# A change to a kernel

A Trainium2 kernel in raw Bass. Each change is traced through the code before it is run; then its result is given, and at the end why.

## The inputs

From the reference program:

~~~python
D_MODEL = 1024
BATCH = 1
SEQ = 1024
DEPTH = 1
DEC_BATCH = 1
DEC_SEQ = 64
PAST_LEN = 512
CHUNK = 64
Q_BLOCK = 128
D_LRU = 1024
N_LRU_HEADS = 8
LRU_HEAD = D_LRU // N_LRU_HEADS
CONV_W = 4
LRU_C = 8.0
N_HEADS = 8
N_KV_HEADS = 2
HEAD_DIM = 128
GROUP = N_HEADS // N_KV_HEADS
D_ATT = N_HEADS * HEAD_DIM
KV_DIM = N_KV_HEADS * HEAD_DIM
N_IDX_HEADS = 8
IDX_DIM = 64
TOPK_MAX = 256
D_MIX = D_LRU + D_ATT
IN_SPLITS = (D_LRU, D_LRU, D_ATT, KV_DIM, KV_DIM, D_ATT, N_IDX_HEADS * IDX_DIM, IDX_DIM, N_IDX_HEADS)
IN_OFFSETS = (1024, 2048, 3072, 3328, 3584, 4608, 5120, 5184)
D_IN = 5192
EPS = 1e-6
kernel_name = "hybrid_rglru_dsa_stream_step"
_drawn_inputs = setup_inputs
def setup_inputs(seed: int = 0) -> dict:
    key = jax.random.key(seed)
    ks = jax.random.split(key, 24)
    f32 = jnp.float32
    nrm = lambda k, s, sc: jax.random.normal(k, s, f32) * sc
    u = jax.random.uniform(ks[20], (DEPTH, D_LRU), f32, 0.9, 0.999)
    p = u ** (1.0 / LRU_C)
    lru_lambda = jnp.log(p) - jnp.log1p(-p)
    return {
        "x_prompt": nrm(ks[0], (BATCH, SEQ, D_MODEL), 1.0),
        "x_sample": nrm(ks[1], (DEC_BATCH, DEC_SEQ, D_MODEL), 1.0),
        "c_prompt": nrm(ks[2], (BATCH, D_MODEL), 1.0),
        "c_sample": nrm(ks[3], (DEC_BATCH, D_MODEL), 1.0),
        "cache_k": nrm(ks[4], (DEPTH, DEC_BATCH, PAST_LEN, N_KV_HEADS, HEAD_DIM), 1.0),
        "cache_v": nrm(ks[5], (DEPTH, DEC_BATCH, PAST_LEN, N_KV_HEADS, HEAD_DIM), 1.0),
        "cache_idx_k": nrm(ks[6], (DEPTH, DEC_BATCH, PAST_LEN, IDX_DIM), 1.0),
        "state_lru_h": nrm(ks[7], (DEPTH, DEC_BATCH, D_LRU), 0.5),
        "state_conv": nrm(ks[8], (DEPTH, DEC_BATCH, CONV_W - 1, D_LRU), 1.0),
        "w_mod": nrm(ks[9], (DEPTH, D_MODEL, 3 * D_MODEL), 0.5 * D_MODEL ** -0.5),
        "b_mod": nrm(ks[10], (DEPTH, 3 * D_MODEL), 0.02),
        "g_norm": 1.0 + nrm(ks[11], (DEPTH, D_MODEL), 0.02),
        "w_in": nrm(ks[12], (DEPTH, D_MODEL, D_IN), D_MODEL ** -0.5),
        "conv_w": nrm(ks[13], (DEPTH, CONV_W, D_LRU), CONV_W ** -0.5),
        "conv_b": nrm(ks[14], (DEPTH, D_LRU), 0.02),
        "w_r": nrm(ks[15], (DEPTH, N_LRU_HEADS, LRU_HEAD, LRU_HEAD), LRU_HEAD ** -0.5),
        "b_r": nrm(ks[16], (DEPTH, N_LRU_HEADS, LRU_HEAD), 0.02),
        "w_i": nrm(ks[17], (DEPTH, N_LRU_HEADS, LRU_HEAD, LRU_HEAD), LRU_HEAD ** -0.5),
        "b_i": nrm(ks[18], (DEPTH, N_LRU_HEADS, LRU_HEAD), 0.02),
        "lru_lambda": lru_lambda,
        "g_a": 1.0 + nrm(ks[19], (DEPTH, D_LRU), 0.02),
        "g_b": 1.0 + nrm(ks[21], (DEPTH, D_ATT), 0.02),
        "w_out": nrm(ks[22], (DEPTH, D_MIX, D_MODEL), D_MIX ** -0.5),
        "g_final": 1.0 + nrm(ks[23], (D_MODEL,), 0.02),
    }
def setup_inputs(seed=0):
    import zlib
    import numpy as np
    out = dict(_drawn_inputs(seed))
    spreads = {}
    factors = {'g_norm': 2.771, 'b_r': 8.0, 'b_i': 7.042, 'g_a': 8.0, 'g_b': 8.0, 'g_final': 2.902}
    for name, (base, spread) in spreads.items():
        noise = np.random.default_rng([zlib.crc32(name.encode()), seed]).standard_normal(out[name].shape)
        drawn = base * np.exp(spread * noise) if base else spread * noise
        out[name] = __import__('jax').numpy.asarray(drawn.astype(out[name].dtype))
    for name, factor in factors.items():
        out[name] = (out[name] * factor).astype(out[name].dtype)
    return out
~~~

## The kernel

This version passes the check below. Parts that the changes do not touch are left out, as marked.

~~~python
import concourse.bass as bass
import concourse.mybir as mybir
import numpy as np
from concourse.alu_op_type import AluOpType as ALU
F32 = mybir.dt.float32
F32R = mybir.dt.float32r
BF16 = mybir.dt.bfloat16
ACT = mybir.ActivationFunctionType
P = 128
D = 1024
KT = D // P
T_PROMPT = 1024
T_SAMPLE = 64
S0 = T_PROMPT + 4
TP = S0 + T_SAMPLE
NCH = 3
CH = TP // NCH
# ... lines 18 to 29 left out
NT = 9
ROUND_ONE_TILES = (7, 6, 5, 4, 3, 2)
XA, ZA, QQ, KK, VV, ZB, IQ, IK = 0, 1024, 2048, 3072, 3328, 3584, 4608, 5120
V_SHIFT, V_SCALE, V_GATE, V_GN, V_CW, V_CB, V_LAM, V_BR, V_BI, V_GA, V_GB, V_H0, V_SC, V_DECAY, NVEC = (
    0, 8, 16, 24, 32, 64, 72, 80, 88, 96, 104, 112, 120, 144, 160)
J_IQ, J_Q, J_K, J_V, J_LRU, J_ZB, J_END = 1, 5, 13, 15, 17, 33, 41
S_LRU, S_ZB = 17, 49
SETS_PER_STEP = 4
def tile_at(i):
    return (i * P, P) if i < NT - 1 else (S0, T_SAMPLE)
# ... lines 40 to 125 left out
TURN_BANK_USERS = [step for step in attention_order() if step[0] in ("turn", "row")]
def turn_bank(kind, n):
    return 4 + TURN_BANK_USERS.index((kind, n)) % 2
# ... lines 129 to 142 stand in the diff
LAST_ROUNDS = 3
FIRST_TILES = (7, 6)
FIRST_ROUNDS = (7, 7, 7, 6, 6, 6)
# ... lines 146 to 150 left out
def build(nc, a):
    def sem(name):
        return nc.alloc_semaphore(name)
    base = (nc.sbuf_base + 31) // 32 * 32
    def at(name, shape, dt, off):
        return nc.alloc_sbuf_tensor_at(name, shape, dt, offset=off)
    def nbytes(shape, dt):
        n = 2 if dt == BF16 else 4
        for s in shape[1:]:
            n *= s
        return (n + 31) // 32 * 32
    class Zone:
        def __init__(self, start):
            self.start = self.end = start
        def take(self, name, shape, dt):
            t = at(name, shape, dt, self.end)
            self.end += nbytes(shape, dt)
            assert self.end <= nc.sbuf_usable_end, (name, self.end)
            return t
    keep = Zone(base)
    ident = keep.take("ident", [P, P], F32)
    ones = keep.take("ones", [P, P], F32)
    vec = keep.take("vec", [P, NVEC], F32)
    mod = keep.take("mod", [P, 16, 2], F32)
    shiftscale = keep.take("shiftscale", [P, KT, 2], F32)
    gate_cols = keep.take("gate_cols", [P, KT, 2], F32)
    silc = keep.take("silc", [P, KT, 2], F32)
# ... lines 178 to 180 left out
    soft = keep.take("soft", [P, 4, KT], F32)
# ... lines 182 to 185 left out
    rstd = keep.take("rstd", [P, 3, NT], F32)
# ... lines 187 to 189 left out
    held = soft[:, 0, 0:1]
    lasts = keep.take("lasts", [P, 8, 8], F32)
    lasts_t = keep.take("lasts_t", [64, P], F32)
    hsq = keep.take("hsq", [P, TP], F32)
    zone_scores = keep.end
    scores = keep.take("scores", [P, SCORES], F32)
    zone_h = keep.end
    zh = Zone(zone_h)
# ... lines 198 to 207 stand in the diff
    zone_wsplit = zw.end
    w_hi = zw.take("w_hi", [P, 2, KT, P], F32R)
    w_lo = zw.take("w_lo", [P, 2, KT, P], F32R)
    zone_s = zw.end
    zs = Zone(zone_s)
    stage = zs.take("stage", [P, 2, TP], F32)
    zone_x = zs.end
    z = Zone(zone_x)
    x_in = z.take("x_in", [P, NT, D], F32)
    x_t = z.take("x_t", [P, KT, TP], F32)
    vrows = z.take("vrows", [P, 2, P], F32)
    z = Zone(zone_x)
    iq_parts = z.take("iq_parts", [P, NH, TP], F32R)
# ... lines 221 to 227 left out
    padded = z.take("padded", [P, TP + 4], F32)
    conv = z.take("conv", [P, TP], F32)
    conv_hi = z.take("conv_hi", [P, TP], F32R)
    conv_lo = z.take("conv_lo", [P, TP], F32R)
    gate_r = z.take("gate_r", [P, TP], F32)
    gate_i = z.take("gate_i", [P, TP], F32)
    decay_t = z.take("decay_t", [P, TP], F32)
    tanh_t = z.take("tanh_t", [P, TP], F32)
    mult = z.take("mult", [P, TP], F32)
    hidden = z.take("hidden", [P, TP], F32)
    silu_z = z.take("silu_z", [P, TP], F32)
    y_a = z.take("y_a", [P, TP], F32)
# ... lines 240 to 268 left out
    probs_a = z.take("probs_a", [P, 4, D], F32)
    o_norm = z.take("o_norm", [P, 512], F32)
    probs_c = at("probs_c", [P, 8, 2 * P], F32, zone_scores)
    probs_b = at("probs_b", [P, 4, D], F32, zone_wsplit)
    z = Zone(zone_h)
    woa_hi = z.take("woa_hi", [P, KT, D], F32R)
    woa_lo = z.take("woa_lo", [P, KT, D], F32R)
    zone_pt = z.end
    pt_hi = z.take("pt_hi", [P, 2, 512], F32R)
    wo_raw = at("wo_raw", [P, 2, D], F32, zone_w)
    z = Zone(zone_x)
    wob_hi = z.take("wob_hi", [P, KT, D], F32R)
    wob_raw = at("wob_raw", [P, KT, D], F32, z.end)
    wob_lo = z.take("wob_lo", [P, KT, D], F32R)
    gf_rows = z.take("gf_rows", [P, D], F32)
    z = Zone(zone_bias + nbytes([P, bias_at(2)], BF16))
    acc = [z.take("acc0", [P, D], F32), z.take("acc1", [P, D], F32), at("acc2", [P, D], F32, zone_pt)]
    x_res = at("x_res", [P, 2, D], F32, zone_w)
    y_fin = at("y_fin", [P, 2, D], F32, zone_s)
# ... lines 288 to 291 left out
    gate_rows = z.take("gate_rows", [P, 2, D], F32)
    y_raw = z.take("y_raw", [P, 2, KT, P], F32)
    ps = nc.alloc_psum_tensor("ps", [P, 8, 512], F32)
    q_s = nc.dram_tensor("q_scratch", [NH, P, TP], F32, kind="Internal").ap()
    k_s = nc.dram_tensor("k_scratch", [NKV, P, TP], F32, kind="Internal").ap()
    zb_s = nc.dram_tensor("zb_scratch", [NH, P, TP], F32, kind="Internal").ap()
    y_s = nc.dram_tensor("y_scratch", [2, KT, P, TP], F32, kind="Internal").ap()
    w_in = a["w_in"].rearrange("l (k p) n -> p (l k) n", p=P)
    w_mod = a["w_mod"].rearrange("l (p k) n -> p (l k) n", k=KT)
    w_out = a["w_out"].rearrange("l (k p) n -> (l k) p n", p=P)
    def f32(ap):
        return ap.bitcast(F32)
    def row_slice(ap, i):
        p, s = ap
        return p[i * P:(i + 1) * P] if i < NT - 1 else s
    x_rows = (a["x_prompt"].rearrange("b t d -> (b t) d"), a["x_sample"].rearrange("b t d -> (b t) d"))
    y_rows = (a["y_prompt"].rearrange("b t d -> (b t) d"), a["y_sample"].rearrange("b t d -> (b t) d"))
# ... lines 309 to 315 stand in the diff
    set_ready = sem("set_ready")
    set_read = sem("set_read")
    const_done = sem("const_done")
    const_zero = sem("const_zero")
    vec_t = sem("vec_t")
    vec_done = sem("vec_done")
    init_done = sem("init_done")
    silc_done = sem("silc_done")
# ... lines 324 to 332 stand in the diff
    mod_ready = sem("mod_ready")
    mod_step = sem("mod_step")
    h_full = sem("h_full")
    h_hi_done = sem("h_hi_done")
    h_lo_done = sem("h_lo_done")
    h_lo_pool = sem("h_lo_pool")
    soft_act = sem("soft_act")
# ... lines 340 to 440 left out
    with block:
        @block.sync
        def _(sp):
            def load_w(j, col, width=P):
                if not isinstance(j, int) or j >= 2:
                    sp.wait_ge(w_lo_done, j - 1)
                slot = load_w.slot
                load_w.slot = 1 - slot
                sp.dma_start(w_raw[:, slot, :, 0:width], w_in[:, :, bass.ds(col, width)]).then_inc(w_landed[slot], 16)
            load_w.slot = 0
            def rows(r0, n, ap, tile=0):
# ... lines 452 to 462 stand in the diff
            rows(V_CB, 8, a["conv_b"].rearrange("l (r c) -> (l r) c", c=P))
            rows(V_LAM, 8, a["lru_lambda"].rearrange("l (r c) -> (l r) c", c=P))
# ... lines 465 to 468 left out
            rows(V_H0, 8, a["state_lru_h"].rearrange("l b (r c) -> (l b r) c", c=P))
            rows(0, 24, a["state_conv"].rearrange("l b j (r c) -> (l b j r) c", c=P), 1)
# ... lines 471 to 484 stand in the diff
                        "l b (s p) d -> p (l b s) d", p=P)).then_inc(cik_in, 16)
            sp.wait_ge(ik_read, 2)
# ... lines 487 to 490 left out
            load_w(J_Q, QQ)
            load_w(J_Q + 1, QQ + P)
# ... lines 493 to 495 left out
            with sp.Fori(0, 4) as i:
                for u in range(2):
                    load_w(i * 2 + (J_Q + 2 + u), i * (2 * P) + (QQ + P * (2 + u)))
# ... lines 499 to 504 left out
            for m in range(4):
                j = J_K + m
                if m < 2:
                    load_w(j + 2, KK + P * (m + 2))
                    sp.wait_ge(set_read, 3 * j + 3)
                    sp.dma_start(k_s[m], stage[:, j % 2, :]).then_inc(staged[j % 2], 16)
                else:
                    load_w(j + 2, XA if m == 2 else ZA)
# ... lines 513 to 526 left out
            def load_gate_block(i):
                if not isinstance(i, int) or i > 0:
                    sp.wait_ge(gate_ready, i)
                sp.dma_start(wg_raw[:, :, :], w_mod[:, :, bass.ds(i * P + 2 * D, P)]).then_inc(wg_in, 16)
# ... lines 531 to 552 left out
            def load_keys():
                sp.wait_ge(v_lo_done, 2)
                for g in range(NKV):
                    sp.dma_start(k_raw[:, g, 0:T_PROMPT], k_s[g, :, 0:T_PROMPT]).then_inc(k_in, 16)
                    sp.dma_start(k_raw[:, g, T_PROMPT + PAST:], k_s[g, :, S0:]).then_inc(k_in, 16)
# ... lines 558 to 671 left out
            sp.dma_start(gf_rows[:, :], a["g_final"].rearrange("(b d) -> b d", b=1).broadcast_to([P, D])).then_inc(gf_in, 16)
# ... lines 673 to 692 left out
        def _(pool):
            pool.memset(ident[:, :], 0.0).then_inc(const_zero, 1)
            pool.wait_ge(const_zero, 1)
            pool.affine_select(out=ident[:, :], in_=ident[:, :], compare_op=ALU.not_equal, fill=1.0, base=0,
                               pattern=[[-1, P]], channel_multiplier=1).then_inc(const_done, 1)
            pool.memset(ones[:, :], 1.0).then_inc(const_done, 1)
            pool.memset(x_t[:, :, T_PROMPT:S0], 0.0).then_inc(const_done, 1)
            pool.memset(hsq[:, :], 0.0).then_inc(hsq_step, 1)
            def split_w(j, slot, width=P):
                pool.wait_ge(w_hi_done, j + 1)
                pool.tensor_tensor(w_lo[:, slot, :, 0:width], w_raw[:, slot, :, 0:width],
                                   f32(w_hi[:, slot, :, 0:width]), ALU.subtract).then_inc(w_lo_done, 1)
            split_w(0, 0, 72)
            split_w(1, 1)
            for k in POOL_LOW:
                pool.wait_ge(h_hi_done, k + 1)
                pool.tensor_tensor(h_lo[:, k, :], x_t[:, k, :], f32(h_hi[:, k, :]), ALU.subtract).then_inc(h_lo_pool, 1)
# ... lines 710 to 712 left out
            for u, (i, h, p_) in enumerate(INDEX_UNITS):
# ... lines 714 to 726 left out
                else:
                    pool.tensor_tensor(r, r, weights, ALU.mult).then_inc(pool_added, 1)
                    pool.wait_ge(pool_added, 2 * v + 1)
                    pool.tensor_tensor(out, out, r, ALU.add).then_inc(pool_added, 1)
# ... lines 731 to 736 left out
            def split_gates(i):
                pool.wait_ge(gw_hi_done, i + 1)
                pool.tensor_tensor(gw_lo[:, :, :], gw_raw[:, :, :], f32(gw_hi[:, :, :]), ALU.subtract).then_inc(gw_lo_done, 1)
            def split_conv(i):
                pool.wait_ge(conv_hi_done, i + 1)
                pool.tensor_tensor(conv_lo[:, :], conv[:, :], f32(conv_hi[:, :]), ALU.subtract).then_inc(conv_lo_done, 1)
# ... lines 743 to 745 left out
            def square_hidden(i):
# ... lines 747 to 749 left out
                pool.tensor_tensor(hsq[:, :], hsq[:, :], mult[:, :], ALU.add).then_inc(hsq_step, 1)
# ... lines 751 to 763 left out
            def scale_zb(m):
                slot = (J_ZB + m) % 2
                pool.wait_ge(set_read, 3 * (S_ZB + m) + 3 if m else 3 * (S_ZB - 2) + 3)
                pool.tensor_tensor(stage[:, slot, :], stage[:, slot, :],
                                   vec[:, V_GB + m:V_GB + m + 1].broadcast_to([P, TP]), ALU.mult).then_inc(zb_scaled, 1)
            def split_q(p_):
# ... lines 770 to 773 left out
                pool.tensor_tensor(q_lo[:, heads, 0:rows_], q_raw[:, heads, 0:rows_], f32(q_hi[:, heads, 0:rows_]),
                                   ALU.subtract).then_inc(q_lo_done, 1)
# ... lines 776 to 779 left out
            for m in range(1, KT):
# ... lines 781 to 783 left out
                if m == 3:
                    pool.wait_ge(v_hi_done, 2)
                    pool.tensor_tensor(v_lo[:, 0:12, :], v_raw[:, 0:12, :], f32(v_hi[:, 0:12, :]),
                                       ALU.subtract).then_inc(v_lo_done, 1)
                    pool.tensor_tensor(v_lo[0:T_SAMPLE, 12, :], v_raw[0:T_SAMPLE, 12, :],
                                       f32(v_hi[0:T_SAMPLE, 12, :]), ALU.subtract).then_inc(v_lo_done, 1)
                if m == 5:
                    pool.wait_ge(k_hi_done, 1)
                    pool.tensor_tensor(k_lo[:, 0, :], k_raw[:, 0, :], f32(k_hi[:, 0, :]), ALU.subtract).then_inc(k_lo_done, 1)
                if m == 6:
                    split_q(0)
            def split_y(e):
                rows_ = tile_at(OUT_ORDER[e][0])[1]
                pool.wait_ge(y_hi_done, e + 1)
                pool.tensor_tensor(y_lo[:, e % 2, :, 0:rows_], y_raw[:, e % 2, :, 0:rows_],
                                   f32(y_hi[:, e % 2, :, 0:rows_]), ALU.subtract).then_inc(y_lo_done, 1)
            pool.wait_ge(ssa_ready, 1)
            pool.memset(hsq[:, :], 0.0).then_inc(osum, 1)
            for kind, n in attention_order():
                if kind == "head":
# ... lines 804 to 807 left out
                    if n % GROUP == GROUP - 1 and 0 <= k < KT:
                        pool.wait_ge(wo_hi_done, k + 1)
                        pool.tensor_tensor(woa_lo[:, k, :], wo_raw[:, k % 2, :], f32(woa_hi[:, k, :]),
                                           ALU.subtract).then_inc(wo_lo_done, 1)
                elif kind == "prep":
                    split_y(n)
                elif kind == "out":
                    t0, r = tile_at(PASSES[n][0])
                    pool.wait_ge(o_sq_done, n + 1)
                    pool.tensor_tensor(o_sq[:, 0:2 * r], o_sq[:, 0:2 * r], o_sq[:, 2 * r:4 * r], ALU.add).then_inc(osum, 1)
                    pool.wait_ge(osum, 3 * n + 2)
                    pool.tensor_tensor(o_sq[:, 0:r], o_sq[:, 0:r], o_sq[:, r:2 * r], ALU.add).then_inc(osum, 1)
                    pool.wait_ge(osum, 3 * n + 3)
                    pool.tensor_tensor(hsq[:, t0:t0 + r], hsq[:, t0:t0 + r], o_sq[:, 0:r], ALU.add).then_inc(osum, 1)
# ... lines 822 to 824 left out
        def _(act):
            act.wait_ge(c_in, 32)
            nc.scalar.activation(silc[:, :, :], craw[:, :, :].rearrange("p b k -> p k b"), ACT.Silu).then_inc(silc_done, 1)
            act.wait_ge(init_done, 1)
            def square_x(i):
# ... lines 830 to 833 left out
                nc.scalar.activation(stage[0:n, i % 2, 0:D], x_in[0:n, i, :], ACT.Square,
                                     accum_out=ssq[0:n, 0, i:i + 1]).then_inc(sq_done, 1)
            def root(n, rows_=P, cols=slice(0, NT)):
                act.wait_ge(rs_step, 6 * n + 1)
                nc.scalar.activation(norm_q[0:rows_, cols], norm_v[0:rows_, cols], ACT.Sqrt).then_inc(rs_sqrt, 1)
            def read_turned(i):
# ... lines 840 to 842 left out
                nc.scalar.activation(x_t[:, :, t0:t0 + n],
                                     ps[:, b:b + 2, :].rearrange("p b (k t) -> p (b k) t", t=P)[:, :, 0:n],
                                     ACT.Copy).then_inc(xt_read, 1)
            for i in EARLY_TILES:
                square_x(i)
            root(0, P, slice(0, len(EARLY_TILES)))
            square_x(4)
            for i in range(4):
# ... lines 851 to 860 stand in the diff
                act.wait_ge(w_landed[slot], loads * 16)
                if s_before is not None:
                    act.wait_ge(set_ready, s_before)
                nc.scalar.activation(w_hi[:, slot, :, 0:width], w_raw[:, slot, :, 0:width], ACT.Copy).then_inc(w_hi_done, 1)
            split_w(0, 1, None, 72)
            split_w(1, 1)
# ... lines 867 to 872 stand in the diff
                    b = 3 * (read_set.parity) + c
                    d = dst[0:m, CH * c:CH * (c + 1)]
                    if bias is None:
# ... lines 876 to 889 left out
            for m in range(4):
                j = J_IQ + m
# ... lines 892 to 970 left out
            def first_tap(i):
# ... lines 972 to 976 left out
                nc.scalar.activation(conv[:, :], padded[:, 0:TP], ACT.Identity, bias=ccol(V_CB),
                                     scale=ccol(V_CW)).then_inc(tap0, 1)
# ... lines 979 to 986 left out
            def lru_step(i, last):
# ... lines 988 to 1003 left out
                nc.scalar.activation(decay_t[:, :], gate_r[:, :], ACT.Exp, scale=gcol(V_DECAY + 8)).then_inc(decays, 1)
# ... lines 1005 to 1159 left out
            for t in range(NT):
# ... lines 1161 to 1164 left out
                root(4 + t, rows_, slice(t, t + 1))
                for _ in range(2):
                    if e < 2 * NT:
                        split_y(e)
                        e += 1
# ... lines 1170 to 1222 stand in the diff
                    if not first:
                        pe.wait_ge(set_read, s * 3 + (c + 1 - 6))
                    out = ps[0:width, 3 * project.parity + c, 0:CH]
                    for k in range(KT):
                        cols = slice(CH * c, CH * (c + 1))
                        x = split3(k, w_hi[:, slot, k, 0:width], w_lo[:, slot, k, 0:width],
                                   h_hi[:, k, cols], h_lo[:, k, cols], out, k == 0, k == KT - 1)
# ... lines 1230 to 1236 stand in the diff
                    pe.wait_ge(h_lo_pool, POOL_LOW.index(k) + 1)
                else:
                    pe.wait_ge(h_lo_done, k + 1 - sum(q < k for q in POOL_LOW))
                for j in range(2):
                    width = (72, P)[j]
                    for c in range(NCH):
                        cols = slice(CH * c, CH * (c + 1))
                        x = split3(k, w_hi[:, j, k, 0:width], w_lo[:, j, k, 0:width], h_hi[:, k, cols], h_lo[:, k, cols],
# ... lines 1245 to 1252 stand in the diff
            pe.wait_ge(set_read, 3)
            pe.wait_ge(vec_done, 1)
            for i in range(NT):
# ... lines 1256 to 1259 left out
                x = nc.tensor.transpose(ps[0:n, 7, c:c + 72], stage[0:72, 0, t0:t0 + n], ident[0:72, 0:72])
                if i in (4, NT - 1):
                    x.then_inc(ik_t, 1)
            for m in range(1, 4):
                j = J_IQ + m
# ... lines 1265 to 1267 left out
            for u, (i, h, p_) in enumerate(INDEX_UNITS):
# ... lines 1269 to 1278 left out
                if q_step_after(u):
                    b, c, k = q_step_after(u)
                    j, cols = J_Q + b, slice(CH * c, CH * (c + 1))
# ... lines 1282 to 1284 left out
                    x = split3(k, w_hi[:, j % 2, k, :], w_lo[:, j % 2, k, :], h_hi[:, k, cols], h_lo[:, k, cols],
# ... lines 1286 to 1316 left out
            def lru_step(i):
# ... lines 1318 to 1323 left out
                for q in range(2):
                    for c in range(NCH):
                        pe.wait_ge(set_read, s0 * 3 + (3 * q + c + 1))
                        cols = slice(CH * c, CH * (c + 1))
# ... lines 1328 to 1349 left out
            nc.tensor.transpose(ps[0:64, 7, 0:P], lasts[:, :, :].rearrange("p v b -> p (v b)"), ident[:, :]).then_inc(lasts_ready, 1)
# ... lines 1351 to 1358 left out
            def out_step_of(e, k):
# ... lines 1360 to 1363 left out
                for q in range(2):
                    cols = slice(512 * q, 512 * (q + 1))
# ... lines 1366 to 1378 left out
            def logits_of(n):
# ... lines 1380 to 1388 left out
                for q in range((keys + 511) // 512):
                    off, w = 512 * q, min(512, keys - 512 * q)
                    cols = slice(k0 + off, k0 + off + w)
# ... lines 1392 to 1395 left out
            for c in range(NCH):
                pe.wait_ge(set_read, 3 * (S_ZB + 7) + c + 1 - 6)
                cols = slice(CH * c, CH * (c + 1))
# ... lines 1399 to 1410 left out
            for kind, n in attention_order():
# ... lines 1412 to 1435 left out
                elif kind == "mix":
# ... lines 1437 to 1446 left out
                    kt, cols = key // P, slice(P * g, P * (g + 1))
# ... lines 1448 to 1475 left out
            def gate_as_rows(b):
                pe.wait_ge(diag_done, 8 * (b + 1))
                for k in range(KT):
                    x = nc.tensor.matmul(ps[:, 4 + 2 * b + k // 4, P * (k % 4):P * (k % 4 + 1)], ones[:, :],
# ... lines 1480 to 1500 left out
        def _(dve):
# ... lines 1502 to 1504 left out
            V.tensor_copy(vec[:, 0:V_DECAY], ps[:, 5, 0:V_DECAY]).then_inc(vec_done, 1)
            dve.wait_ge(vec_done, 1)
            def inv_rms(n, src, dst, rows_=P, cols=slice(0, NT)):
                v, q, t = norm_v[0:rows_, cols], norm_q[0:rows_, cols], norm_t[0:rows_, cols]
                src, dst = src[0:rows_, cols], dst[0:rows_, cols]
                V.tensor_scalar(v, src, 1.0 / D, EPS, ALU.mult, ALU.add).then_inc(rs_step, 1)
# ... lines 1511 to 1516 left out
                dve.wait_ge(rs_step, 6 * n + 4)
                V.tensor_scalar(t, t, -0.5, 1.5, ALU.mult, ALU.add).then_inc(rs_step, 1)
# ... lines 1519 to 1542 stand in the diff
                steps[0] += 1
                ins.then_inc(soft_step, 1)
                dve.wait_ge(soft_step, steps[0])
            e_, s_, q_, p_ = (soft[:, n, :] for n in range(4))
            soft_next(V.tensor_scalar(s_, e_, 2.0, None, ALU.add))
# ... lines 1548 to 1551 left out
            for d in (13, 11, 9, 7, 5, 3):
                soft_next(V.scalar_tensor_tensor(p_, p_, 1.0 / d, q_, ALU.add, ALU.mult))
            soft_next(V.scalar_tensor_tensor(p_, p_, 1.0, s_, ALU.add, ALU.mult))
            soft_next(V.tensor_scalar(q_, vec[:, V_LAM:V_LAM + 8], -1.0, 0.0, ALU.mult, ALU.max))
# ... lines 1556 to 1594 stand in the diff
            for src, k0, n in ((stage[0:IDX, 0, 0:T_PROMPT], 0, T_PROMPT), (ps[0:IDX, 6, :], T_PROMPT, PAST),
                               (stage[0:IDX, 0, S0:TP], T_PROMPT + PAST, T_SAMPLE)):
                cols = slice(k0, k0 + n)
                V.tensor_copy(ik_hi[0:IDX, cols], src).then_inc(ik_parts, 1)
                V.tensor_copy(ik_hi[IDX:P, cols], src).then_inc(ik_parts, 1)
                dve.wait_ge(ik_parts, n_ik + 1)
                V.tensor_tensor(ik_lo[0:IDX, cols], src, f32(ik_hi[0:IDX, cols]), ALU.subtract).then_inc(ik_parts, 1)
                V.tensor_tensor(ik_lo[IDX:P, cols], src, f32(ik_hi[0:IDX, cols]), ALU.subtract).then_inc(ik_parts, 1)
# ... lines 1603 to 1606 left out
            lower, upper = slice(0, IDX), slice(IDX, P)
            for m in range(4):
                j = J_IQ + m
# ... lines 1610 to 1614 left out
                V.tensor_tensor(iq_parts[upper, 2 * m, :], src[lower], f32(iq_parts[lower, 2 * m, :]),
                                ALU.subtract).then_inc(iq_done, 1)
                V.tensor_tensor(iq_parts[lower, 2 * m + 1, :], src[upper], f32(iq_parts[upper, 2 * m + 1, :]),
                                ALU.subtract).then_inc(iq_done, 1)
# ... lines 1619 to 1621 left out
            V.memset(soft[:, 3, 0:1], 0.0).then_inc(select, 1)
            dve.wait_ge(iw_done, 2)
            for u, (i, h, p_) in enumerate(INDEX_UNITS):
# ... lines 1625 to 1633 left out
                else:
                    dve.wait_ge(index_added, v - len(pieces_of(i)) + 1)
                    x = V.scalar_tensor_tensor(out, relu[0:rows_, v % 3, 0:n], iw[0:rows_, i, h:h + 1], out,
                                               ALU.mult, ALU.add)
# ... lines 1638 to 1676 left out
            V.memset(soft[:, 1, 0:1], 0.0).then_inc(lru, 1)
            V.memset(soft[:, 2, 0:1], 0.0).then_inc(ya_out, 1)
            def col(v, i):
                return vec[:, bass.ds(i + v, 1)]
            def other_taps(i):
# ... lines 1682 to 1684 left out
                for j in range(1, 4):
                    V.scalar_tensor_tensor(conv[:, :], padded[:, j:j + TP], col(V_CW + 8 * j, i), conv[:, :],
                                           ALU.mult, ALU.add).then_inc(taps, 1)
                    dve.wait_ge(taps, i * 3 + (j + 1))
            def lru_step(i, last):
                select_round(EARLY, i * PER_STEP + n_select)
                dve.wait_ge(decays, i * 2 + 2)
                V.scalar_tensor_tensor(mult[:, :], mult[:, :], 1.0, tanh_t[:, :], ALU.add, ALU.mult).then_inc(mult_sq, 1)
# ... lines 1693 to 1696 left out
                V.memset(decay_t[:, S0 - 1:S0], 0.0).then_inc(lru, 1)
# ... lines 1698 to 1701 left out
                V.tensor_copy(mult[:, S0 - 1:S0], col(V_H0, i)).then_inc(lru, 1)
                dve.wait_ge(lru, i * 7 + 5)
                dve.wait_ge(hsq_step, i * 2 + 1)
                V.tensor_tensor_scan(hidden[:, :], decay_t[:, :], mult[:, :], 0.0, ALU.mult, ALU.add).then_inc(lru, 1)
                dve.wait_ge(lru, i * 7 + 6)
                V.tensor_copy(lasts[:, 6:8, bass.ds(i, 1)],
                              hidden[:, T_PROMPT - 1:TP:TP - T_PROMPT].unsqueeze(2)).then_inc(lru, 1)
# ... lines 1709 to 1723 left out
            V.tensor_tensor(gate_cols[:, :, :], ps[:, 7, 0:16].rearrange("p (m b) -> p m b", b=2),
                            vec[:, V_GATE:V_GATE + 8].unsqueeze(2).broadcast_to([P, 8, 2]), ALU.add).then_inc(gate_read, 1)
# ... lines 1726 to 1743 left out
            V.tensor_tensor(k_lo[:, 1, :], k_raw[:, 1, :], f32(k_hi[:, 1, :]), ALU.subtract).then_inc(k_lo_dve, 1)
# ... lines 1745 to 1773 left out
            def scale_first(t):
# ... lines 1775 to 1779 left out
                V.tensor_scalar(acc[t % 3][r, :], banks(e, r), rstd[r, 1, t:t + 1], None, ALU.mult).then_inc(a_scaled, 1)
# ... lines 1781 to 1783 left out
            for kind, n in attention_order():
                if kind == "head":
# ... lines 1786 to 1794 left out
                    V.tensor_tensor_reduce(probs_of(n)[0:rows_, 0:keys], src, bias[0:rows_, bias_at(i):bias_at(i) + keys],
                                           -SM_SCALE, -NEG, ALU.add, ALU.min, small[0:rows_, 0, c:c + 1]).then_inc(logits, 1)
                elif kind == "turn":
# ... lines 1798 to 1803 left out
                    V.tensor_tensor(pt_lo[0:kr, n % 2, 0:GROUP * rows_], ps[0:kr, turn_bank("turn", n), 0:GROUP * rows_],
                                    f32(pt_hi[0:kr, n % 2, 0:GROUP * rows_]), ALU.subtract).then_inc(pt_lo_done, 1)
# ... lines 1806 to 1830 left out
            def split_wob(k):
                dve.wait_ge(wo_hi_done, KT + k + 1)
                src = wo_raw[:, k % 2, :] if k < 2 else wob_raw[:, k, :]
                V.tensor_tensor(wob_lo[:, k, :], src, f32(wob_hi[:, k, :]), ALU.subtract).then_inc(wob_lo_done, 1)
# ... lines 1835 to 1846 left out
            for t in range(NT):
# ... lines 1848 to 1853 left out
                V.scalar_tensor_tensor(w, banks(e, r), rstd[r, 2, t:t + 1], w, ALU.mult, ALU.add).then_inc(out_step, 1)
# ... lines 1855 to 1860 left out
                V.tensor_tensor(y, w, x_res[r, t % 2, :], ALU.add).then_inc(out_step, 1)
                dve.wait_ge(fin_sq, t + 1)
                inv_rms(4 + t, ssq[:, 0, :], rstd[:, 0, :], rows_, slice(t, t + 1))
                V.scalar_tensor_tensor(y, y, rstd[r, 0, t:t + 1], gf_rows[r, :], ALU.mult, ALU.mult).then_inc(fin_done, 1)
# ... lines 1865 to 1893 left out
~~~

## The check

Each version is built for the chip and then run in the instruction-level simulator with its race detector on. The run must end, and the outputs must be finite and agree with the reference within bounds. A version can fail by a data race, a semaphore race, a deadlock, NaN or inf, wrong values, a read of memory that it has not written, or a refusal by the build. The simulator fills memory that was never written with NaN and refuses most reads of bytes that still belong to an earlier tile.

## Change 1, to the kernel above

~~~diff
--- before.py
+++ after.py
@@ -129,14 +129,11 @@
 def turn_bank_user_before(kind, n):
     r = TURN_BANK_USERS.index((kind, n))
     return TURN_BANK_USERS[r - 2] if r >= 2 else None
-MOD_CHUNKS = 8
-MOD_CH = 2 * D // MOD_CHUNKS
-DVE_CHUNKS = (3, 4)
-PE_CHUNKS = tuple(m for m in range(MOD_CHUNKS) if m not in DVE_CHUNKS)
-DVE_COLS = slice(MOD_CH * DVE_CHUNKS[0], MOD_CH * (DVE_CHUNKS[-1] + 1))
+MOD_PAIRS = 4
+MOD_CH = D // MOD_PAIRS
 EARLY_TILES = (0, 1, 2, 3)
 LATE_TILES = (4, 5, 6, 7, 8)
-POOL_LOW = (2, 5)
+POOL_LOW = (1, 3, 5, 7)
 SHARED_ROUNDS = TOPK_S // 8
 Q_ROUNDS = 12
 TOPK_ROUNDS = TOPK_P // 8
@@ -198,10 +195,9 @@
     h_hi = zh.take("h_hi", [P, KT, TP], F32R)
     h_lo = zh.take("h_lo", [P, KT, TP], F32R)
     z = Zone(zone_scores)
-    x_diags = z.take("x_diags", [P, NT, P], F32)
-    mod_rows = z.take("mod_rows", [P, 2 * D], F32)
-    mod_acc = z.take("mod_acc", [P, 2, MOD_CH * len(DVE_CHUNKS)], F32)
-    w_mod_raw = at("w_mod_raw", [P, KT, 2 * D], F32, zone_h)
+    mod_acc = z.take("mod_acc", [P, MOD_PAIRS, 2, MOD_CH], F32)
+    w_shift = [at(f"w_shift{m}", [P, KT, MOD_CH], F32, zone_h + nbytes([P, 2, TP], F32) * m) for m in range(MOD_PAIRS)]
+    w_scale = [at(f"w_scale{m}", [P, KT, MOD_CH], F32, zone_h + nbytes([P, KT + 2 * m, TP], F32)) for m in range(MOD_PAIRS)]
     zone_w = zh.end
     zw = Zone(zone_w)
     w_raw = zw.take("w_raw", [P, 2, KT, P], F32)
@@ -309,7 +305,8 @@
     vec_in = sem("vec_in")
     c_in = sem("c_in")
     x_in_s = [sem(f"x_in{i}") for i in range(NT)]
-    wmod_in = [sem(f"wmod_in{i}") for i in range(MOD_CHUNKS)]
+    shift_in = [sem(f"shift_in{i}") for i in range(MOD_PAIRS)]
+    scale_in = [sem(f"scale_in{i}") for i in range(MOD_PAIRS)]
     w_landed = [sem(f"w_landed{i}") for i in range(2)]
     w_hi_done = sem("w_hi_done")
     w_lo_done = sem("w_lo_done")
@@ -324,9 +321,7 @@
     sq_done = sem("sq_done")
     rs_step = sem("rs_step")
     rs_sqrt = sem("rs_sqrt")
-    x_diag = sem("x_diag")
-    mod_chunk = sem("mod_chunk")
-    mod_rows_done = sem("mod_rows_done")
+    x_scaled = sem("x_scaled")
     mod_acc_step = sem("mod_acc_step")
     xt_ready = sem("xt_ready")
     xt_read = sem("xt_read")
@@ -452,11 +447,10 @@
                 sp.dma_start(vrows[r0:r0 + n, tile, :], ap).then_inc(vec_in, 16)
             sp.dma_start(craw[:, 0, :], a["c_prompt"].rearrange("b (p k) -> p (b k)", k=KT)).then_inc(c_in, 16)
             sp.dma_start(craw[:, 1, :], a["c_sample"].rearrange("b (p k) -> p (b k)", k=KT)).then_inc(c_in, 16)
-            def load_mod(m):
-                cols = slice(MOD_CH * m, MOD_CH * (m + 1))
-                sp.dma_start(w_mod_raw[:, :, cols], w_mod[:, :, cols]).then_inc(wmod_in[m], 16)
-            load_mod(0)
-            load_mod(1)
+            def load_pair(m):
+                sp.dma_start(w_scale[m][:, :, :], w_mod[:, :, D + MOD_CH * m:D + MOD_CH * (m + 1)]).then_inc(scale_in[m], 16)
+                sp.dma_start(w_shift[m][:, :, :], w_mod[:, :, MOD_CH * m:MOD_CH * (m + 1)]).then_inc(shift_in[m], 16)
+            load_pair(0)
             rows(V_SHIFT, 24, a["b_mod"].rearrange("l (r c) -> (l r) c", c=P))
             rows(V_GN, 8, a["g_norm"].rearrange("l (r c) -> (l r) c", c=P))
             rows(V_CW, 32, a["conv_w"].rearrange("l j (r c) -> (l j r) c", c=P))
@@ -471,14 +465,14 @@
             for i in range(NT):
                 n = tile_at(i)[1]
                 sp.dma_start(x_in[0:n, i, :], row_slice(x_rows, i)).then_inc(x_in_s[i], 16)
-                if i == 3:
-                    load_mod(2)
-            for m in range(3, MOD_CHUNKS):
-                load_mod(m)
             load_w(0, IK, 72)
+            load_w(J_IQ, IQ)
+            for m in range(1, MOD_PAIRS):
+                load_pair(m)
             for m in range(4):
-                load_w(J_IQ + m, IQ + P * m)
-                if m == 0:
+                if m > 0:
+                    load_w(J_IQ + m, IQ + P * m)
+                else:
                     sp.wait_ge(h_lo_done, KT - len(POOL_LOW))
                     sp.wait_ge(h_lo_pool, len(POOL_LOW))
                     sp.dma_start(cache_ik[:, :, :], a["cache_idx_k"].rearrange(
@@ -851,10 +845,6 @@
                 square_x(5 + i)
                 read_turned(i)
             root(1, P, slice(len(EARLY_TILES), NT))
-            act.wait_ge(vec_done, 1)
-            nc.scalar.activation(soft[:, 0, :], vec[:, V_LAM:V_LAM + 8], ACT.Abs).then_inc(soft_act, 1)
-            act.wait_ge(soft_act, 1)
-            nc.scalar.activation(soft[:, 0, :], soft[:, 0, :], ACT.Exp, scale=-1.0).then_inc(soft_act, 1)
             for i in LATE_TILES:
                 read_turned(i)
             def split_w(slot, loads, s_before=None, width=P):
@@ -867,6 +857,10 @@
             for k in range(KT):
                 act.wait_ge(h_full, 2 * k + 2)
                 nc.scalar.activation(h_hi[:, k, :], x_t[:, k, :], ACT.Copy).then_inc(h_hi_done, 1)
+            act.wait_ge(vec_done, 1)
+            nc.scalar.activation(soft[:, 0, :], vec[:, V_LAM:V_LAM + 8], ACT.Abs).then_inc(soft_act, 1)
+            act.wait_ge(soft_act, 1)
+            nc.scalar.activation(soft[:, 0, :], soft[:, 0, :], ACT.Exp, scale=-1.0).then_inc(soft_act, 1)
             def read_set(s, dst, func, m=P, bias=None):
                 for c in range(NCH):
                     act.wait_ge(set_ready, s * 3 + (c + 1))
@@ -1170,53 +1164,44 @@
         @block.tensor
         def _(pe):
             pe.wait_ge(silc_done, 1)
-            def mod_part(m):
-                pe.wait_ge(wmod_in[m], 16)
-                n = PE_CHUNKS.index(m)
-                if n >= 2:
-                    pe.wait_ge(mod_rows_done, n - 1)
-                for k in range(KT):
-                    x = nc.tensor.matmul(ps[0:2, 6 + n % 2, 0:MOD_CH], silc[:, k, :],
-                                         w_mod_raw[:, k, MOD_CH * m:MOD_CH * (m + 1)],
+            def shift_part(m):
+                pe.wait_ge(shift_in[m], 16)
+                for j in range(2 * m, 2 * m + 2):
+                    cols = slice(P * (j - 2 * m), P * (j - 2 * m + 1))
+                    for k in range(KT):
+                        nc.tensor.matmul(ps[:, 7, 2 * j:2 * j + 2], w_shift[m][:, k, cols], silc[:, k, :],
                                          start=(k == 0), stop=(k == KT - 1))
-                x.then_inc(mod_chunk, 1)
+            def scale_sums(m):
+                pe.wait_ge(mod_acc_step, 16 * (m + 1))
+                for j in range(2 * m, 2 * m + 2):
+                    cols = slice(P * (j - 2 * m), P * (j - 2 * m + 1))
+                    for b in range(2):
+                        c = 16 + 2 * j + b
+                        x = nc.tensor.matmul(ps[:, 7, c:c + 1], mod_acc[:, m, b, cols], ones[:, 0:1], start=True, stop=True)
+                x.then_inc(mod_ready, 1)
             def turn_x(i):
                 n = tile_at(i)[1]
-                pe.wait_ge(x_diag, i + 1)
+                pe.wait_ge(x_scaled, i + 1)
                 if i == 2:
                     pe.wait_ge(vec_done, 1)
                 if i >= 3:
                     pe.wait_ge(xt_read, i - 2)
                 for k in range(KT):
                     b = 2 * (i % 3) + k // 4
-                    x = nc.tensor.matmul(ps[:, b, P * (k % 4):P * (k % 4) + n], x_in[0:n, i, P * k:P * (k + 1)],
-                                         x_diags[0:n, i, 0:n], start=True, stop=True)
+                    x = nc.tensor.transpose(ps[:, b, P * (k % 4):P * (k % 4) + n], x_in[0:n, i, P * k:P * (k + 1)],
+                                            ident[0:n, 0:n])
                 x.then_inc(xt_ready, 1)
-            mod_part(0)
+            shift_part(0)
             pe.wait_ge(const_done, 3)
             pe.wait_ge(vec_in, 16 * 11)
             nc.tensor.transpose(ps[:, 5, 0:120], vrows[0:120, 0, :], ident[0:120, 0:120])
             nc.tensor.transpose(ps[:, 5, 120:144], vrows[0:24, 1, :], ident[0:24, 0:24]).then_inc(vec_t, 1)
-            mod_part(1)
             for i in EARLY_TILES:
                 turn_x(i)
-            mod_part(2)
+            scale_sums(0)
             for i in LATE_TILES:
                 turn_x(i)
-            for m in PE_CHUNKS[3:]:
-                mod_part(m)
-            pe.wait_ge(xt_read, NT)
-            pe.wait_ge(mod_acc_step, 2 * KT)
-            dve_blocks = range(DVE_COLS.start // P, DVE_COLS.stop // P)
-            for m in dve_blocks:
-                for b in range(2):
-                    cols = slice(P * m - DVE_COLS.start, P * (m + 1) - DVE_COLS.start)
-                    nc.tensor.matmul(ps[:, 0, 2 * m + b:2 * m + b + 1], mod_acc[:, b, cols], ones[:, 0:1],
-                                     start=True, stop=True)
-            pe.wait_ge(mod_rows_done, len(PE_CHUNKS))
-            for m in (m for m in range(16) if m not in dve_blocks):
-                x = nc.tensor.transpose(ps[:, 0, 2 * m:2 * m + 2], mod_rows[0:2, P * m:P * (m + 1)], ident[0:2, 0:2])
-            x.then_inc(mod_ready, 1)
+            shift_part(1)
             def project(j, s, slot, width=P, first=False):
                 pe.wait_ge(w_lo_done, j + 1)
                 for c in range(NCH):
@@ -1230,7 +1215,6 @@
                     x.then_inc(set_ready, 1)
                 project.parity = 1 - project.parity
             project.parity = 0
-            pe.wait_ge(mod_step, 1)
             pe.wait_ge(w_lo_done, 2)
             for k in range(KT):
                 if k in POOL_LOW:
@@ -1245,8 +1229,13 @@
                                    ps[0:width, 3 * j + c, 0:CH], k == 0, k == KT - 1)
                         if k == KT - 1:
                             x.then_inc(set_ready, 1)
+                if k % 2 and k < KT - 1:
+                    m = (k + 1) // 2
+                    scale_sums(m)
+                    if m + 1 < MOD_PAIRS:
+                        shift_part(m + 1)
             pe.wait_ge(cik_in, 16)
-            pe.wait_ge(mod_step, 1)
+            pe.wait_ge(mod_step, 2 * MOD_PAIRS)
             for t in range(4):
                 x = nc.tensor.transpose(ps[0:IDX, 6, P * t:P * (t + 1)], cache_ik[:, t, :], ident[:, :])
             x.then_inc(cik_t, 1)
@@ -1519,24 +1508,59 @@
                 dve.wait_ge(rs_step, 6 * n + 5)
                 V.tensor_tensor(dst, dst, t, ALU.mult).then_inc(rs_step, 1)
                 dve.wait_ge(rs_step, 6 * n + 6)
-            def read_mod(m):
-                n = PE_CHUNKS.index(m)
-                dve.wait_ge(mod_chunk, n + 1)
-                V.tensor_copy(mod_rows[0:2, MOD_CH * m:MOD_CH * (m + 1)], ps[0:2, 6 + n % 2, 0:MOD_CH]).then_inc(mod_rows_done, 1)
-            def diag_x(i):
-                V.tensor_scalar(x_diags[:, i, :], ident[:, :], rstd[:, 0, i:i + 1], None, ALU.mult).then_inc(x_diag, 1)
+            def add_scale(m):
+                dve.wait_ge(scale_in[m], 16)
+                for k in range(KT):
+                    for b in range(2):
+                        out, w = mod_acc[:, m, b, :], w_scale[m][:, k, :]
+                        if k == 0:
+                            x = V.tensor_scalar(out, w, silc[:, k, b:b + 1], None, ALU.mult)
+                        else:
+                            dve.wait_ge(mod_acc_step, 16 * m + 2 * k + b - 1)
+                            x = V.scalar_tensor_tensor(out, w, silc[:, k, b:b + 1], out, ALU.mult, ALU.add)
+                        x.then_inc(mod_acc_step, 1)
+            def scale_x(i):
+                n = tile_at(i)[1]
+                V.tensor_scalar(x_in[0:n, i, :], x_in[0:n, i, :], rstd[0:n, 0, i:i + 1], None, ALU.mult).then_inc(x_scaled, 1)
+            dve.wait_ge(silc_done, 1)
             dve.wait_ge(const_done, 3)
-            read_mod(0)
-            read_mod(1)
+            add_scale(0)
             dve.wait_ge(sq_done, len(EARLY_TILES))
             inv_rms(0, ssq[:, 0, :], rstd[:, 0, :], P, slice(0, len(EARLY_TILES)))
             for i in EARLY_TILES:
-                diag_x(i)
+                scale_x(i)
             dve.wait_ge(sq_done, NT)
             inv_rms(1, ssq[:, 0, :], rstd[:, 0, :], P, slice(len(EARLY_TILES), NT))
             for i in LATE_TILES:
-                diag_x(i)
-            read_mod(2)
+                scale_x(i)
+            def take_mod(m):
+                pair = slice(2 * m, 2 * m + 2)
+                dve.wait_ge(mod_ready, m + 1)
+                V.tensor_tensor(mod[:, :, :].rearrange("p (s j) b -> p s j b", s=2)[:, :, pair, :],
+                                ps[:, 7, 0:32].rearrange("p (s j b) -> p s j b", s=2, b=2)[:, :, pair, :],
+                                vec[:, 0:16].rearrange("p (s j) -> p s j", s=2)[:, :, pair].unsqueeze(3).broadcast_to([P, 2, 2, 2]),
+                                ALU.add).then_inc(mod_step, 1)
+                dve.wait_ge(mod_step, 2 * m + 1)
+                V.scalar_tensor_tensor(shiftscale[:, pair, :], mod[:, 8 + 2 * m:10 + 2 * m, :], 1.0,
+                                       vec[:, V_GN + 2 * m:V_GN + 2 * m + 2].unsqueeze(2).broadcast_to([P, 2, 2]),
+                                       ALU.add, ALU.mult).then_inc(mod_step, 1)
+                dve.wait_ge(mod_step, 2 * m + 2)
+            def h_low(k):
+                dve.wait_ge(h_hi_done, k + 1)
+                V.tensor_tensor(h_lo[:, k, :], x_t[:, k, :], f32(h_hi[:, k, :]), ALU.subtract).then_inc(h_lo_done, 1)
+            for m in range(MOD_PAIRS):
+                take_mod(m)
+                if m == 0:
+                    dve.wait_ge(xt_read, NT)
+                for k in (2 * m, 2 * m + 1):
+                    for b, cols in ((0, slice(0, S0)), (1, slice(S0, TP))):
+                        V.tensor_scalar(x_t[:, k, cols], x_t[:, k, cols], shiftscale[:, k, b:b + 1], mod[:, k, b:b + 1],
+                                        ALU.mult, ALU.add).then_inc(h_full, 1)
+                for k in (2 * m, 2 * m + 1):
+                    if k not in POOL_LOW:
+                        h_low(k)
+                if m + 1 < MOD_PAIRS:
+                    add_scale(m + 1)
             dve.wait_ge(soft_act, 2)
             steps = [0]
             def soft_next(ins):
@@ -1556,39 +1580,6 @@
             soft_next(V.scalar_tensor_tensor(p_, p_, 2.0, q_, ALU.mult, ALU.add))
             soft_next(V.tensor_scalar(vec[:, V_DECAY:V_DECAY + 8], p_, 8.0, None, ALU.mult))
             soft_next(V.tensor_scalar(vec[:, V_DECAY + 8:V_DECAY + 16], p_, -8.0, None, ALU.mult))
-            for m in DVE_CHUNKS:
-                dve.wait_ge(wmod_in[m], 16)
-            for k in range(KT):
-                for b in range(2):
-                    if k == 0:
-                        x = V.tensor_scalar(mod_acc[:, b, :], w_mod_raw[:, k, DVE_COLS], silc[:, k, b:b + 1], None, ALU.mult)
-                    else:
-                        dve.wait_ge(mod_acc_step, 2 * k + b - 1)
-                        x = V.scalar_tensor_tensor(mod_acc[:, b, :], w_mod_raw[:, k, DVE_COLS], silc[:, k, b:b + 1],
-                                                   mod_acc[:, b, :], ALU.mult, ALU.add)
-                    x.then_inc(mod_acc_step, 1)
-            for m in PE_CHUNKS[3:]:
-                read_mod(m)
-            dve.wait_ge(mod_ready, 1)
-            V.tensor_tensor(mod[:, :, :], ps[:, 0, 0:32].rearrange("p (m b) -> p m b", b=2),
-                            vec[:, 0:16].unsqueeze(2).broadcast_to([P, 16, 2]), ALU.add).then_inc(mod_step, 1)
-            dve.wait_ge(mod_step, 1)
-            V.scalar_tensor_tensor(shiftscale[:, :, :], mod[:, 8:16, :], 1.0,
-                                   vec[:, V_GN:V_GN + 8].unsqueeze(2).broadcast_to([P, 8, 2]),
-                                   ALU.add, ALU.mult).then_inc(mod_step, 1)
-            dve.wait_ge(mod_step, 2)
-            dve.wait_ge(xt_read, NT)
-            dve.wait_ge(const_done, 3)
-            def h_low(k):
-                dve.wait_ge(h_hi_done, k + 1)
-                V.tensor_tensor(h_lo[:, k, :], x_t[:, k, :], f32(h_hi[:, k, :]), ALU.subtract).then_inc(h_lo_done, 1)
-            for k in range(KT):
-                for b, cols in ((0, slice(0, S0)), (1, slice(S0, TP))):
-                    V.tensor_scalar(x_t[:, k, cols], x_t[:, k, cols], shiftscale[:, k, b:b + 1], mod[:, k, b:b + 1],
-                                    ALU.mult, ALU.add).then_inc(h_full, 1)
-                if k >= 1 and k - 1 not in POOL_LOW:
-                    h_low(k - 1)
-            h_low(KT - 1)
             dve.wait_ge(cik_t, 1)
             dve.wait_ge(set_read, 3)
             n_ik = 0
~~~

### Trace

1. The hunks in order.
 - Constants: `MOD_PAIRS = 4`, `MOD_CH = 256`, `POOL_LOW = (1, 3, 5, 7)`.
 - Buffers: `x_diags`, `mod_rows` and `w_mod_raw` go. `mod_acc` becomes [P,4,2,256]. `w_shift[m]` and `w_scale[m]` lie over `h_hi` and `h_lo`.
 - Semaphores: `shift_in`, `scale_in` and `x_scaled` replace `wmod_in`, `x_diag`, `mod_chunk` and `mod_rows_done`.
 - SP: `load_pair(0)` early, pairs 1 to 3 after two `load_w` calls.
 - ACT: the two `soft` activations move behind the `h_hi` loop.
 - PE: `shift_part` and `scale_sums` write bank 7. `turn_x` uses plain transposes. The wait on `mod_step` before the first projection goes, and the later one becomes 8.
 - DVE: `add_scale`, `scale_x` and `take_mod` per pair, then the affine step and `h_low`.

2. Space and overlap. One k slab of `h_hi` is 1092*4 = 4368 bytes, so `nbytes([P, 2, TP])` is 8736, and a weight tile is 8*256*4 = 8192. `w_shift[m]` covers only `h_hi` slabs 2m and 2m+1; `w_scale[m]` covers only `h_lo` slabs 2m and 2m+1. The last ends at 14*4368 + 8192 = 69344, below 69888, so it does not reach `w_raw`. `mod_acc` takes 8192 bytes where the removed buffers took 4608 + 8192 + 4096. This closes.

3. Can `h_hi` overwrite a weight still being read? ACT writes slab 2m after `act.wait_ge(h_full, 2 * k + 2)`. DVE raises `h_full` for that pair only after `dve.wait_ge(mod_ready, m + 1)`. PE raises `mod_ready` on the last matmul of `scale_sums(m)`, behind `shift_part(m)`. The Trainium skill (TensorE) says matmuls complete in program order, so the increment covers the shift reads. `w_scale[m]` is read by DVE, and `mod_acc_step` 16(m+1) passes through PE into `mod_ready`. Pool's slab 1 waits for `h_hi_done` 2, which is later still. Closed.

4. `add_scale` counts. For m=0, k=1, b=0 the wait is 1, and k=0, b=0 was increment 1. For k=7, b=1 the wait is 14, and the preceding write of that `out` (k=6, b=1) is increment 14. For m=3, k=1, b=0 the wait is 49, the first increment of that pair. `silc` is covered by `dve.wait_ge(silc_done, 1)`. Correct.

5. `scale_x` writes `x_in` in place. ACT's square reads it first: tiles 0 to 3 are behind `sq_done` 4, the rest behind `sq_done` 9. The last step of `inv_rms` waits for `rs_step` 6n+6, so `rstd` is ready. `turn_x(i)` waits for `x_scaled` i+1. Tile 8 uses 64 rows in the scale, the input and `ident[0:n, 0:n]`. Banks are 2*(i%3)+k//4; tile 3 returns to banks 0 and 1 behind `xt_read` 1, and tile 2 reaches bank 5 behind `vec_done`. Closed.

6. Deadlock? PE runs shift 0, early tiles, scale sums 0, late tiles, shift 1, then k=0 and k=1. For k=0 it needs `h_lo_done` 1; DVE gives it after `take_mod(0)` and ACT's first `h_hi`. For k=1 it needs `h_lo_pool` 1. Then `scale_sums(1)` needs 32 steps, which `add_scale(1)` gives straight after `h_low(0)`. For k=2 the wait is 3-1 = 2, and for k=6 it is 7-3 = 4. After k=5, `scale_sums(3)` runs and no further shift. SP issues all pairs before its wait on `h_lo_done` 4, which DVE reaches with k=0, 2, 4, 6. The moved `soft` activations precede DVE's `soft_act` wait without depending on it. No cycle in the printed lines.

7. Does the removed `pe.wait_ge(mod_step, 1)` expose banks 0 to 5? The first projection waits for `h_lo_done` 1, which follows DVE's `dve.wait_ge(xt_read, NT)`. Those banks have been read by then.

8. Indices and values of `take_mod`. Column s*16 + 2j + b matches `2 * j` for the shift and `16 + 2 * j + b` for the scale. For pair 1 it reads columns 4 to 7 and 20 to 23, all written. The second instruction waits for `mod_step` 2m+1 and the readers follow 2m+2. In bank 7 each group finishes before the next `start`, and `start` clears bits and not data, so finished sums survive. Values are right.

9. What orders DVE's read of bank 7 against PE's next writes there? PE has, with m=1 after k=1:
 `scale_sums(m)` ending in `x.then_inc(mod_ready, 1)`, then `shift_part(m + 1)`.
 `shift_part(2)` waits only for `shift_in[2]`, a DMA that SP issues with no wait on `mod_step`. Its matmuls write `ps[:, 7, 8:12]`. DVE is released by the same `mod_ready` 2 and reads `ps[:, 7, 0:32]` sliced to columns 4 to 7 and 20 to 23. The bytes are disjoint, but bank and all four quadrants are the same.

10. Does an indirect edge order them? `scale_sums(2)` waits for `mod_acc_step` 48, which follows `take_mod(1)`, but it comes after `shift_part(2)` and the k=2, 3 projections. The k=1 projection precedes `mod_ready` 2. `pe.wait_ge(mod_step, 2 * MOD_PAIRS)` stands after the whole loop. So nothing orders the pair; the same holds for `take_mod(0)` against `shift_part(1)` and `take_mod(2)` against `shift_part(3)`.

11. How near are they in time? For m=0, DVE reads just after `scale_x(8)`, while PE still has the transposes of tile 8, so they probably miss. For m=1, once the weights have landed, PE starts 32 small matmuls straight after the increment that frees DVE, so overlap is likely. The Trainium skill (PSUM) says a TensorE write and a VectorE read on one bank and quadrant collide even at disjoint columns, and asks for a guard by bank. The replaced code put successive parts in `6 + n % 2`, with `mod_rows_done` before reuse.

12. Weighing. Space, counts, overlays, indices and progress hold. The fault is the unordered access to bank 7, first structurally at `take_mod(0)` with `shift_part(1)` and most likely in time at `take_mod(1)` with `shift_part(2)`. The doubt is whether the detector judges by bank or by bytes; by bytes alone the version would pass. The forecast is a PSUM bank conflict reported as a data race.

Verdict before the run: it fails with a data race (chance of passing: 36 in 100).

### Result

The version failed with a data race.

~~~text
PsumBankConflict: PSUM bank conflict (core 0): PE WRITE(ps) and the earlier DVE READ(ps) both use PSUM bank 7, partitions 0-31, and nothing orders them: the earlier instruction is DVE instruction #40 and engine PE is only synchronized with DVE instructions through #39.
Prior Instruction I-7376 : DVE TensorTensor wait:S[mod_ready]>=1 out=[dt.float32@mod_52_set:[[32, 128], [16, 2], [1, 4]]] in=[dt.float32@ps_set+3584:[[4096, 128], [16, 2], [1, 4]], dt.float32@vec_51_set:[[160, 128], [8, 2], [1, 2], [0, 2]]] op=AluOpType.add  update:S[mod_step]++1
Current Instruction I-2704 :  PE Matmult wait:S[shift_in1]>=16 out=[dt.float32@ps_set+3588:[[4096, 128], [1, 2]]] in=[dt.float32@silc_55_set:[[16, 128], [1, 2]], dt.float32@w_shift1_76_set:[[2048, 128], [1, 128]]] start_tensor_calc=True stop_tensor_calc=False tile_size=(128, 128) tile_position=(0, 0) 
~~~

## Trying a fix

Steps 9 and 10 found this: PE matmul I-2704 of `shift_part(1)` writes bank 7 while `take_mod(0)`, DVE #40 (I-7376), is ordered only through #39. PE needs `mod_step` 2m-1 before `shift_part(m)`; one wait inside the function covers pairs 1 to 3.

~~~diff
--- before.py
+++ after.py
@@ -1167,4 +1167,6 @@
             def shift_part(m):
                 pe.wait_ge(shift_in[m], 16)
+                if m > 0:
+                    pe.wait_ge(mod_step, 2 * m - 1)
                 for j in range(2 * m, 2 * m + 2):
                     cols = slice(P * (j - 2 * m), P * (j - 2 * m + 1))
~~~

The waits are 1, 3 and 5, exactly the increments of the bank 7 reads in `take_mod(0)` to `take_mod(2)`. Each needs only a `mod_ready` that PE raised earlier, so no cycle arises. DVE orders its `mod_step` increments by its own waits, so the counts are unambiguous. `scale_sums(m)` follows the guarded `shift_part(m)`. The remaining risk is a second fault hidden so far, in the overlays or in left-out lines. Chance of passing: 87 in 100.

The patched version passed the check.

The run confirms that the three waits order bank 7, and the check found no second fault; the patched version was not run on a chip. The patch cures the fault. It gives up the overlap of `take_mod(m)`'s first instruction with `shift_part(m + 1)`, which one shared bank cannot allow. All three pairs are covered, but none was tested alone.

## Why change 1 failed

The deciding rule is in the Trainium skill's PSUM page: two engines on one bank and quadrant must be ordered, even at different columns.

Before the change, the final sums lay in bank 0. DVE's read of them was guarded by `mod_ready`, and `pe.wait_ge(mod_step, 1)` held PE's next writes to that bank behind the read.

A chip is exposed too: the skill measured `PSUM_COLLISION` and wrong reads when such accesses overlap. Whether these overlap in time was not run.

The trace in hindsight. Steps 9 and 10 decided it, and step 12 named the reported pair, `take_mod(0)` with `shift_part(1)`, as the first structurally. Step 11 is false in "PE starts 32 small matmuls": `shift_part` has 2 blocks times 8 k, so 16. Its remarks that m=0 would "probably miss" and that overlap at m=1 is likely were guesses about timing; the message reports missing order at m=0, and the actual times remain not run. The result settles step 12's doubt: the detector judges by bank and partitions, since columns 4 and 5 are not among those read. The patched version passed with the bytes unchanged and only order added, which agrees. Numbers of the trace that hold on a recount include 69344 and 69888 bytes, and waits 1, 14 and 49.

To carry over. When a change gathers several pairs' results in one PSUM bank and reads them pair by pair, check that each later TensorE write to that bank is ordered after the preceding VectorE or ScalarE read of a quadrant that both touch, by a wait of its own or through other waits, even where the columns differ. A producer's semaphore such as `mod_ready` orders only the read after the write, not the next write after the read.
